# A change to a kernel

A Trainium2 kernel in raw Bass. Each change is traced through the code before it is run; then its result is given, and at the end why.

## The inputs

From the reference program:

~~~python
D_MODEL = 1024
BATCH = 1
SEQ = 256
DEPTH = 2
GRID_W = 64
N_EVEN = (DEPTH + 1) // 2
N_ODD = DEPTH // 2
D_FF = 4 * D_MODEL
NORM_EPS = 1e-6
SSD_HEAD_DIM = 64
SSD_WIDTH = D_MODEL
SSD_HEADS = SSD_WIDTH // SSD_HEAD_DIM
SSD_GROUPS = 2
SSD_STATE = 128
SSD_CONV = 5
SSD_CHUNK = 128
SSD_CONV_CH = SSD_WIDTH + 2 * SSD_GROUPS * SSD_STATE
NA_HEAD_DIM = 64
NA_WIDTH = D_MODEL
NA_HEADS = NA_WIDTH // NA_HEAD_DIM
NA_KH_MAX = 8
NA_KW = 16
AB_IN = SSD_WIDTH + SSD_CONV_CH + 2 * SSD_HEADS + 3 * NA_WIDTH
AB_MIX = SSD_WIDTH + NA_WIDTH
ML_HEADS = 8
ML_DV = 2 * D_MODEL // ML_HEADS
ML_DK = ML_DV // 2
ML_CHUNK = 128
ML_WIDTH = ML_HEADS * ML_DV
ML_QK = ML_HEADS * ML_DK
ML_IN = 2 * ML_QK + 2 * ML_WIDTH + 4 * ML_HEADS
_first_inputs = first_inputs
_narrow_inputs = first_inputs
MEM_LEN = 256
D_FF_2 = 2816
FFN_RES = 0.5
EPS = 1e-6
MIX_W = D_MODEL
CONV_W = D_MODEL // 4
CONV_LEN = 3
HG_HEAD_DIM = 64
HG_W = 3 * D_MODEL // 8
HG_HEADS = HG_W // HG_HEAD_DIM
CHUNK = 64
def setup_inputs(seed=0):
    out = dict(first_inputs(seed))
    for name, value in second_inputs(seed + 1).items():
        if name != "x":
            out[name + "_2"] = value
    return out
def setup_inputs(seed=0):
    import zlib
    import numpy as np
    out = dict(_drawn_inputs(seed))
    spreads = {}
    factors = {'ffn1_norm_2': 4.512,
     'conv_b_2': 5.649,
     'hgrn_lb_logits_2': 8.0,
     'hgrn_norm_2': 6.655,
     'rwkv_a0_2': 3.425,
     'rwkv_k_k_2': 8.0,
     'rwkv_ln_w_2': 8.0,
     'rwkv_ln_b_2': 8.0,
     'xattn_norm_2': 8.0,
     'mem_norm_2': 8.0,
     'ffn2_norm_2': 6.203,
     'final_norm_2': 2.806}
    for name, (base, spread) in spreads.items():
        noise = np.random.default_rng([zlib.crc32(name.encode()), seed]).standard_normal(out[name].shape)
        drawn = base * np.exp(spread * noise) if base else spread * noise
        out[name] = jnp.asarray(drawn.astype(out[name].dtype))
    for name, factor in factors.items():
        out[name] = (out[name] * factor).astype(out[name].dtype)
    return out
~~~

## The kernel

This version passes the check below. Parts that the changes do not touch are left out, as marked.

~~~python
import concourse.bass as bass
from concourse import mybir
F32 = mybir.dt.float32
I32 = mybir.dt.int32
ALU = mybir.AluOpType
ACT = mybir.ActivationFunctionType
AX = mybir.AxisListType
P = 128
L = 256
TB = L // P
D = 1024
DB = D // P
FF = 4 * D
NEG = -1.0e30
EPS = 1e-6
R = 4
SLOT = 4096
SSD_H, SSD_P = 16, 64
CONV_B = 12
NA_H, NA_D, GW, KH = 16, 64, 64, 4
ML_H, ML_DV = 8, 256
ADA_T = 6 * D // 512
ADA_0 = 4
POS_ZX = [4, 6, 8, 10, 12]
POS_DT = 14
POS_QK = [16, 18, 20, 21]
POS_V = [22, 23]
POS_AOUT = 36
POS_MLP = [40, 73]
POS_MQK = 56
POS_MG = POS_MQK + 4
POS_MVO = POS_MG + 1
POS_MOUT = POS_MVO + 8
POS_C = 89
C_TILES = 52
EV_ZX, EV_DT, EV_QK, EV_V = 0, 5, 6, 10
EV_MLP = [12, 33]
EV_MQK = 20
EV_MG = 24
EV_MVO = 25
EV_C = 41
O_F1, O_F1O, O_MIX, O_K, O_MO, O_V, O_Q, O_WO, O_F2, O_F2O = 0, 11, 17, 25, 27, 29, 31, 33, 35, 46
E_F1, E_MIX, E_K, E_V, E_Q, E_F2, C_EVS = 0, 11, 19, 21, 23, 25, 36
FB = 22
PACK = {}
# ... lines 46 to 49 left out
PACK_LB = 83
PACK_N = 89
LEVELS = (128, 64, 32, 16, 8, 4, 2, 1)
RW_C = 0.606531
HP = 3
PE_MARKS = [f"level{m}" for m in LEVELS[:-2]] + ["tokens"] + [f"level{m}" for m in LEVELS[-2:]] + \
# ... lines 56 to 61 left out
ACT_MARKS = ["lb_exp", "hg_exp", "hg_k", "hg_ln", "exp128", "exp64", "exp32", "hg_g", "att2_evac", "exp16", "exp8",
# ... lines 63 to 65 left out
DVE_MARKS = ["lb_arg", "hg_in", "hg_mix", "diff128", "diff64", "qk128", "diff32", "qk64", "diff16", "qk32",
# ... lines 67 to 72 left out
def loaded(pos):
    gated = lambda q: q >= POS_C and ((q - POS_C) % C_TILES < O_F1O or O_F2 <= (q - POS_C) % C_TILES < O_F2O)
    return 16 * sum(2 if gated(q) else 1 for q in range(pos % R, pos + 1, R))
def pos_ada(l, t):
    return 24 + t if l == 1 else t if t < ADA_0 else 2 * t - 3
def ada_on_vector(l, t):
    return t >= ADA_0 if l == 0 else t % 2 == 0
class Marks:
    def __init__(self, sem, names):
        self.sem, self.names, self.k = sem, list(names), 0
    def at(self, name, l):
        return l * len(self.names) + self.names.index(name) + 1
    def done(self, ins, name):
        assert self.names[self.k % len(self.names)] == name, (self.names[self.k % len(self.names)], name)
        self.k += 1
        ins.then_inc(self.sem, 1)
def build(nc, ctx, a, out):
    def sb(name, shape, dt=F32):
        return nc.alloc_sbuf_tensor(name, shape, dt)
    s = {}
    def sem(*names):
        for n in names:
            s[n] = nc.alloc_semaphore(n)
    sem("const", "packs", "pack_zero", "small", "x_in", "cols_T", "cols", "cond",
        "dve_chain", "act_chain", "pool_chain", "mod_in",
        "ada_ev", "ada_sum", "mod_rows", "mod_T", "coef", "gain_in", "gate_bc", "gate_done",
        "x_ready", "ssq", "y_ssq", "y_half", "xn_ready", "xn_T", "hT_act", "hT_dve",
        "ev_act", "ev_dve", "hid",
        "bias_mm", "bias_ev",
        "dt_ln", "U_ready", "U_T", "U_cols", "alog_e",
        "conv", "conv_silu", "z_silu", "X_T", "X_ev", "CB", "ss_arg", "ss_exp", "ss_M", "ss_y", "y_gated",
        "y_sq", "y_sum", "y_rs", "y_ssd",
        "na_s", "na_max", "na_exp", "na_p", "na_pT", "na_pT_ev", "na_o", "na_y",
        "gate_small", "perm", "g_IF", "g_neg", "g_ln", "g_rows2", "g_T", "g_cols", "head_gain",
        "o_sig", "o_gain", "ml_arg", "ml_S", "ml_exp", "ml_M", "ml_num", "ml_h", "ml_rs", "ml_y", "ml_yT",
        "ml_yT_act", "ml_yT_dve",
        "stored")
    sem("masks", "c_packs", "c_lowrank", "c_cols_T", "c_cols", "mem_in", "mem_ss", "mem_xn", "mem_T", "memT_act",
        "memT_dve", "final_in", "pe_mix", "act_mix", "dve_mix", "pool_mix", "xa_s", "xa_max", "xa_exp", "xa_p", "xa_pT",
        "xa_pT_act", "xa_pT_dve", "xa_o", "xa_y_act", "xa_y_dve", "out_ready")
    w_loaded = [nc.alloc_semaphore(f"w_loaded{i}") for i in range(R)]
    w_used = [nc.alloc_semaphore(f"w_used{i}") for i in range(R)]
# ... lines 115 to 119 left out
    gains = sb("gains", [P, 2, D])
    modrow = sb("modrow", [P, 3, 512])
    modpack = sb("modpack", [48, P])
    modT = sb("modT", [P, 2, 48])
    coef = sb("coef", [P, 2, 2, DB])
    cols = sb("cols", [P, 248])
    stat = sb("stat", [P, 16])
    ident = sb("ident", [P, P])
    ones = sb("ones", [P, P])
    tri = sb("tri", [P, 2, P])
# ... lines 130 to 135 left out
    ps = nc.alloc_psum_tensor("ps", [P, 8, 512], F32)
    def ring_k(slot, n):
        return ring[:, slot, 0:8 * n].rearrange("p (k n) -> p k n", n=n)
    def ring_o(slot, kb):
        return ring[:, slot, 0:kb * D].rearrange("p (k n) -> p k n", n=D)
# ... lines 141 to 146 left out
    ADA_BANK = [4, 2]
    relu = xn[:, :, :].rearrange("p b (u n) -> p (b u) n", u=2)
    X = xn[:, :, :]
# ... lines 150 to 160 left out
    C_ADAB, C_NG, C_CW, C_CB, C_SN, C_C = 0, 96, 160, 220, 232, 240
# ... lines 162 to 166 left out
    LV_MASK = {m: mk[:, i, :] for i, m in enumerate((1, 2, 4, 8, 16, 32, 64))}
# ... lines 168 to 235 left out
    def rounds(eng, n, body):
        full = n // R
        if full > 1:
            with eng.Fori(0, full) as i:
                for j in range(R):
                    body(j, i, i * R + j)
        rest = range(full * R if full > 1 else 0, n)
        for t in rest:
            body(t, 0, t)
# ... lines 245 to 247 left out
    def _(sp):
        def load(pos, i, dst, src, skip_wait=False):
            if pos >= R or not isinstance(i, int):
                sp.wait_ge(w_used[pos % R], pos // R + i)
            sp.dma_start(dst, src).then_inc(w_loaded[pos % R], 16)
        def cols_tiles(pos, n, w, c0=0):
            rounds(sp, n, lambda j, i, t: load(pos + j, i, ring_k((pos + j) % R, 512),
                                               w[:, :, bass.ds(t * 512 + c0, 512)]))
        def out_tiles(pos, n, w, kblocks=4):
            rounds(sp, n, lambda j, i, t: load(pos + j, i, ring_o((pos + j) % R, 4),
                                               w[:, bass.ds(t * 4, 4), :]))
        for t in range(R):
            load(t, 0, ring_k(t, 512), ada_w[0][:, :, t * 512:t * 512 + 512])
        def one_tile(pos, w, c0, n=512):
            load(pos, 0, ring_k(pos % R, n), w[:, :, c0:c0 + n])
        first = [(pos, w_in, 512 * t) for t, pos in enumerate(POS_ZX)] + [(POS_DT, w_in, 2560, 32)] + \
            [(pos, w_in, QKV0 + 512 * t) for t, pos in enumerate(POS_QK)] + \
            [(pos, w_in, QKV0 + 2048 + 512 * t) for t, pos in enumerate(POS_V)] + \
            [(pos_ada(0, t), ada_w[0], 512 * t) for t in range(ADA_0, ADA_T)]
        for tile in sorted(first, key=lambda f: f[0]):
            one_tile(*tile)
        cols_tiles(pos_ada(1, 0), ADA_T, ada_w[1])
        out_tiles(POS_AOUT, 4, w_outA)
        cols_tiles(POS_MLP[0], 8, w1[0])
# ... lines 272 to 278 left out
        def gated_tiles(pos, w):
            v = w.rearrange("(k p) (g n) -> p k g n", p=P, g=2)
            def one(j, i, t):
                sp.wait_ge(w_used[(pos + j) % R], (pos + j) // R + i)
                for g in range(2):
                    sp.dma_start(ring_k((pos + j) % R, 512)[:, :, 256 * g:256 * g + 256],
                                 v[:, :, g, bass.ds(t * 256, 256)]).then_inc(w_loaded[(pos + j) % R], 16)
            rounds(sp, FB // 2, one)
        def down_tiles(pos, w):
            out_tiles(pos, 5, w)
            load(pos + 5, 0, ring_o((pos + 5) % R, 2), w[:, 20:22, :])
# ... lines 290 to 307 left out
    def _(pool):
        chain = [0]
        def link(ins):
            chain[0] += 1
            ins.then_inc(s["pool_chain"], 1)
            pool.wait_ge(s["pool_chain"], chain[0])
        def keep(t, pattern, base, mult, fill, cmp=ALU.is_ge):
            link(pool.affine_select(out=t, in_=t, compare_op=cmp, fill=fill, base=base, pattern=pattern,
                                    channel_multiplier=mult))
        pool.memset(rpb_pack, 0.0).then_inc(s["pack_zero"], 1)
        pool.wait_ge(s["pack_zero"], 1)
        link(pool.memset(ident[:, :], 0.0))
        link(pool.memset(ones[:, :], 1.0))
        link(pool.memset(Urow[:, :], 0.0))
# ... lines 322 to 326 left out
        link(pool.memset(wmask, 0.0))
        keep(ident[:, :], [[-1, P]], 0, 1, 1.0, ALU.not_equal)
        keep(tri[:, 0, :], [[1, P]], 0, -1, NEG)
        keep(tri[:, 1, :], [[-1, P]], 0, 1, NEG)
        keep(dirs[:, 0:1], [[0, 1]], -16, 1, 1.0)
        keep(dirs[:, 1:2], [[0, 1]], -16, 1, 0.0)
        link(pool.memset(dirsB[:, 0:1], -1.0))
        link(pool.memset(dirsB[:, 1:2], 1.0))
        keep(dirsB[:, 0:1], [[0, 1]], -8, 1, 1.0)
        keep(dirsB[:, 1:2], [[0, 1]], -8, 1, 0.0)
        for half in range(2):
            keep(band[32 * half:32 * half + 31, :], [[1, 191]], -78 - 64 * half, 1, 1.0, ALU.not_equal)
        for half in range(2):
            v = wmask[64 * half:64 * half + 64, :]
            keep(v[:, 0:48], [[1, 48]], 8, -1, NEG)
            keep(v[:, 16:64], [[-1, 48]], 7 - 16, 1, NEG)
        pool.sem_inc(s["const"], 1)
        for l in range(2):
            for c in range(3):
                pool.wait_ge(s["ada_ev"], ADA_T * l + (4 if c == 0 and l == 0 else ADA_T))
                for q in range(4):
                    pool.dma_start(modpack[16 * c + 4 * q:16 * c + 4 * q + 4, :],
                                   modrow[32 * q:32 * q + 1, c, :].rearrange("o (r n) -> o r n", n=P))\
                        .then_inc(s["mod_rows"], 16)
        pool.wait_ge(s["x_ready"], 4)
        pool.memset(mv[:, :, :, 256:257], 1.0).then_inc(s["g_cols"], 1)
        pool.wait_ge(s["o_sig"], 1)
        pool.wait_ge(s["head_gain"], 16)
        for b in range(TB):
            ins = pool.tensor_tensor(mo[:, b, :], mo[:, b, :], xn[:, :, :].rearrange("p b n -> p (b n)"), ALU.mult)
        ins.then_inc(s["o_gain"], 1)
        pool.wait_ge(s["x_ready"], 6)
        for m, t in LV_MASK.items():
            v = t.rearrange("p (i u r) -> p i u r", u=2, r=m)
            link(pool.memset(t, 0.0))
# ... lines 362 to 380 left out
    def _(act):
        chain = [0]
        def link(ins):
            chain[0] += 1
            ins.then_inc(s["act_chain"], 1)
            act.wait_ge(s["act_chain"], chain[0])
        def rsqrt(dst, src, scale):
            link(act.activation(dst, src, ACT.Ln, bias=eps_c[0:dst.shape[0], :], scale=scale))
            return act.activation(dst, dst, ACT.Exp, scale=-0.5)
        def load_mod_bias(l):
            v = a["ada_b"][l].rearrange("(c q n) -> q c n", c=3, q=4)
            for q in range(4):
                act.dma_start(modrow[32 * q:32 * q + 1, :, :], v[q:q + 1]).then_inc(s["mod_in"], 16)
        act.dma_start(packs[0], a["ada_b"].rearrange("l (r n) -> (l r) n", n=P)).then_inc(s["packs"], 16)
        act.dma_start(packs[1][0:64], a["norm_g"].rearrange("l s (r n) -> (l s r) n", n=P)).then_inc(s["packs"], 16)
# ... lines 396 to 412 left out
        for i in range(2):
            act.dma_start(gains[:, i, :], a["norm_g"][0, 1 + 2 * i:2 + 2 * i, :].to_broadcast([P, D]))\
                .then_inc(s["gain_in"], 16)
        act.wait_ge(s["cols"], 1)
        act.activation(cT, cT, ACT.Silu).then_inc(s["cond"], 1)
        def table():
            link(act.activation(stat[:, 12:13], eps_c[:, :], ACT.Sqrt))
        def norm_stats(site, gated=None):
            table()
            for b in range(TB):
                if gated is not None:
                    if b == 0:
                        act.wait_ge(s["y_half"], site)
                    else:
                        act.wait_ge(w_used[gated % R], gated // R + 1)
                    link(act.activation(xn[:, b, :], ps[:, 2 * b:2 * b + 2, :], ACT.Square, accum_out=stat[:, 4 + b:5 + b]))
                    act.activation(stat[:, 6 + b:7 + b], stat[:, 4 + b:5 + b], ACT.Sqrt, bias=eps_c[:, :], scale=1.0 / D)\
                        .then_inc(s["y_ssq"], 1)
                if site == 0:
                    act.wait_ge(s["x_in"], 16)
                else:
                    act.wait_ge(s["x_ready"], 2 * site - 1 + b)
                link(act.activation(xn[:, b, :], x[:, b, :], ACT.Square, accum_out=stat[:, b:b + 1]))
                act.activation(stat[:, 2 + b:3 + b], stat[:, b:b + 1], ACT.Sqrt, bias=eps_c[:, :], scale=1.0 / D)\
                    .then_inc(s["ssq"], 1)
        def norm_out(site, A, B):
            for b in range(2):
                act.wait_ge(s["xn_T"], 4 * site + 2 * b + 1)
                for u in range(2):
                    k = 2 * b + u
                    ins = act.activation(hT[:, k, :], ps[:, 4 + b, u * L:(u + 1) * L], ACT.Identity,
                                         scale=A[:, k:k + 1], bias=B[:, k:k + 1] if B is not None else 0.0)
            ins.then_inc(s["hT_act"], 1)
        def tile_out(pos, ev, dst):
            act.wait_ge(w_used[pos % R], pos // R + 1)
            act.activation(dst, ps[:, 2 * (ev % 2), 0:512], ACT.Copy).then_inc(s["ev_act"], 1)
        def chan(t0, t):
            return pT[:, t0 + 4 * t:t0 + 4 * t + 2, :].rearrange("p b n -> p (b n)")
        norm_stats(0)
        act.wait_ge(s["coef"], 1)
        norm_out(0, coef[:, 0, 0, :], modT[:, 0, 0:8])
        for t in range(5):
            tile_out(POS_ZX[t], EV_ZX + t, chan(0, t))
        act.wait_ge(s["small"], 64)
        act.activation(small[0:32, 2:3], small[0:32, 1:2], ACT.Exp).then_inc(s["alog_e"], 1)
        act.wait_ge(w_used[POS_DT % R], POS_DT // R + 1)
        act.activation(dtw[:, 0, :], ps[0:32, 2 * (EV_DT % 2), 0:L], ACT.Identity, bias=small[0:32, 0:1])\
            .then_inc(s["ev_act"], 1)
        act.wait_ge(s["ev_dve"], EV_DT + 1)
        link(act.activation(dtw[:, 1, :], dtw[:, 1, :], ACT.Exp))
        act.activation(dtw[:, 1, :], dtw[:, 1, :], ACT.Ln, bias=1.0).then_inc(s["dt_ln"], 1)
        for t in range(4):
            tile_out(POS_QK[t], EV_QK + t, chan(20, t))
            if t > 0:
                act.wait_ge(s["conv"], t)
                act.activation(cvT[:, 4 * t - 4:4 * t, :], cvT[:, 4 * t - 4:4 * t, :], ACT.Silu)\
                    .then_inc(s["conv_silu"], 1)
        for t in range(2):
            tile_out(POS_V[t], EV_V + t, v_na[:, 0, 512 * t:512 * t + 512])
        act.wait_ge(s["ev_dve"], EV_ZX + 5)
        act.activation(pT[:, 0:8, :], pT[:, 0:8, :], ACT.Silu).then_inc(s["z_silu"], 1)
        for b in range(2):
            act.wait_ge(s["X_T"], b + 1)
            act.activation(X[:, 0, 512 * b:512 * b + 512], ps[:, 2 + b, :], ACT.Copy).then_inc(s["X_ev"], 1)
        act.wait_ge(s["mod_rows"], 192)
        act.wait_ge(s["gate_done"], 1)
        load_mod_bias(1)
        act.wait_ge(s["U_cols"], 1)
        for i in range(2 * SSD_H):
            h, d = i // 2, i % 2
            r = d * 16 + h
            n0 = L if d == 0 else P
            act.wait_ge(s["ss_arg"], i + 1)
            if i >= 2:
                act.wait_ge(s["ss_M"], i - 1)
            act.activation(ssE[:, i % 2, 0:n0], ps[:, i % 2, 0:n0], ACT.Exp, bias=Ucol[:, 0, 0, r:r + 1])
            act.activation(ssE[:, i % 2, n0:384], ps[:, i % 2, n0:384], ACT.Exp, bias=Ucol[:, 1, 0, r:r + 1])\
                .then_inc(s["ss_exp"], 1)
        act.wait_ge(s["y_gated"], 8)
        act.activation(cvT[:, 0:8, :], pT[:, 0:8, :], ACT.Square).then_inc(s["y_sq"], 1)
        act.wait_ge(s["y_sum"], 1)
        rsqrt(cvT[:, 8, :], ps[:, 4, 0:L], 1.0 / D).then_inc(s["y_rs"], 1)
        def na_probs(h):
            act.wait_ge(s["na_max"], h + 1)
            for b in range(TB):
                ins = act.activation(naS[:, h % 2, b * L:(b + 1) * L], naS[:, h % 2, b * L:(b + 1) * L], ACT.Exp,
                                     bias=naM[:, h % 2, b:b + 1], accum_out=naM[:, h % 2, 2 + b:3 + b])
            ins.then_inc(s["na_exp"], 1)
        def na_transposed(h):
            act.wait_ge(s["na_pT"], h + 1)
            if h >= 1:
                act.wait_ge(s["na_o"], h)
            act.activation(naPT[:, :, :], ps[:, 2 + h % 2, :], ACT.Copy).then_inc(s["na_pT_ev"], 1)
# ... lines 506 to 510 left out
        def mlp_out_act(l):
            def body(j, i, t):
                pos, ev = POS_MLP[l] + j, EV_MLP[l] + j
                act.wait_ge(w_used[pos % R], pos // R + 1 + i)
                act.activation(relu[:, j, :], ps[:, 2 * (ev % 2), :], ACT.Relu).then_inc(s["ev_act"], 1)
            rounds(act, 8, body)
        norm_stats(1, POS_AOUT + 3)
        act.wait_ge(s["coef"], 2)
        norm_out(1, coef[:, 0, 1, :], modT[:, 0, 24:32])
        mlp_out_act(0)
        norm_stats(2, POS_MLP[0] + 15)
        act.wait_ge(s["x_ready"], 4)
        for i in range(2):
            act.dma_start(gains[:, i, :], a["norm_g"][1, 1 + 2 * i:2 + 2 * i, :].to_broadcast([P, D]))\
                .then_inc(s["gain_in"], 16)
        act.dma_start(gate_bias[:, :], a["ml_gate_b"].rearrange("o g h -> (g h) o")).then_inc(s["gate_small"], 16)
        norm_out(2, coef[:, 1, 0, :], modT[:, 1, 0:8])
        act.wait_ge(s["hT_dve"], 3)
        act.dma_start(xn[:, :, :].rearrange("p b n -> p (b n)"), a["ml_head_norm"].to_broadcast([P, 2 * D]))\
# ... lines 530 to 553 left out
        def head_squares(h):
            act.wait_ge(s["ml_h"], 2 * h + 2)
            for b in range(TB):
                ins = act.activation(hid[:, 28 + 3 * b, :], mh[:, b, 256 * h:256 * h + 256], ACT.Square, accum_out=mstat[:, b, h:h + 1])
            link(ins)
        for i in range(2 * ML_H):
# ... lines 560 to 565 left out
            act.activation(mE[:, i % 2, n0:384], ps[:, i % 2, n0:384], ACT.Exp, bias=mcol[:, 1, 0, r:r + 1])\
                .then_inc(s["ml_exp"], 1)
            if i >= 5 and i % 2 == 1:
                head_squares((i - 5) // 2)
        head_squares(6)
# ... lines 571 to 585 left out
        def load_low_rank(l):
            act.dma_start(lowA[0:64], a["rwkv_w2_2"][l]).then_inc(s["c_lowrank"], 16)
            act.dma_start(lowA[64:128], a["rwkv_a2_2"][l]).then_inc(s["c_lowrank"], 16)
            act.dma_start(lowG, a["rwkv_g2_2"][l]).then_inc(s["c_lowrank"], 16)
        load_low_rank(0)
        mlp_out_act(1)
        def gated_out_act(ev0, pos0):
            def body(j, i, t):
                pos, ev = pos0 + j, ev0 + j
                act.wait_ge(w_used[pos % R], pos // R + 1 + i)
                act.activation(relu[:, j % 4, :], ps[:, 2 * (ev % 2), :], ACT.Silu).then_inc(s["ev_act"], 1)
            rounds(act, FB // 2, body)
        def mixer_act(l, p0, e0):
            mark = marks["act"].done
            DV, PV = (lambda n: at["dve"](n, l)), (lambda n: at["pe"](n, l))
            act.wait_ge(s["dve_mix"], DV("lb_arg"))
            mark(act.activation(lbc[:, 1:3, :], lbc[:, 1:3, :], ACT.Exp), "lb_exp")
            def proj_out(t):
                tile_out(p0 + O_MIX + t, e0 + E_MIX + t, flat(cpT[:, 4 * t:4 * t + 2, :]))
            def decay(n):
                m, v = LEVELS[n], (hgD, hgC)[n % 2]
                act.wait_ge(s["dve_mix"], DV(f"diff{m}"))
                mark(act.activation(v, v, ACT.Exp), f"exp{m}")
# ... lines 609 to 762 left out
    def _(pe):
        def weights(pos, i=0):
            pe.wait_ge(w_loaded[pos % R], loaded(pos) + i * (loaded(pos) - loaded(pos - R)) if pos >= R else 16)
        def banks_free(ev, i=0, per=0):
            if ev >= 2 or not isinstance(i, int):
                pe.wait_ge(s["ev_act"], ev - 1 + i * R)
                pe.wait_ge(s["ev_dve"], ev - 1 + i * R)
        def channel_tile(pos, ev, i=0, src=hT, between=None):
            weights(pos, i)
            banks_free(ev, i)
            w = ring_k(pos % R, 512)
            for m in range(4):
                o = ps[:, 2 * (ev % 2) + m // 2, (m % 2) * L:(m % 2 + 1) * L]
                for k in range(DB):
                    last = pe.matmul(o, w[:, k, m * P:(m + 1) * P], src[:, k, :], start=(k == 0), stop=(k == DB - 1))
                if m == 1 and between is not None:
                    between()
            last.then_inc(w_used[pos % R], 1)
        def token_tile(pos, ev, i=0, src=hT, bank=None):
            weights(pos, i)
            if bank is None:
                banks_free(ev, i)
                bank = 2 * (ev % 2)
            w = ring_k(pos % R, 512)
            for b in range(TB):
                for k in range(DB):
                    last = pe.matmul(ps[:, bank + b, :], src[:, k, b * P:(b + 1) * P], w[:, k, :],
                                     start=(k == 0), stop=(k == DB - 1))
            last.then_inc(w_used[pos % R], 1)
        def out_product(pos, n_k, src, ready):
            tiles = (n_k + 3) // 4
            for t in range(tiles):
# ... lines 795 to 797 left out
                for b in range(TB):
                    for kb in range(min(4, n_k - 4 * t)):
                        k = 4 * t + kb
                        for c in range(2):
                            last = pe.matmul(ps[:, 2 * b + c, :], src[:, k, b * P:(b + 1) * P],
                                             w[:, kb, c * 512:(c + 1) * 512], start=(k == 0), stop=(k == n_k - 1))
                    if t == tiles - 1 and b == 0:
                        last.then_inc(s["y_half"], 1)
                last.then_inc(w_used[(pos + t) % R], 1)
        def norm_transposes(site, first=None):
            for b in range(TB):
                pe.wait_ge(s["xn_ready"], 2 * site + b + 1)
                for bank in (0, 2, 1, 3):
                    if first is not None and b == 0:
                        first(bank)
                    for u in range(2):
                        k = 2 * bank + u
                        last = pe.transpose(ps[:, 4 + bank, u * L + b * P:u * L + (b + 1) * P],
                                            xn[:, b, k * P:(k + 1) * P], ident[:, :])
                    if b == 1:
                        last.then_inc(s["xn_T"], 1)
        def hT_ready(site):
            pe.wait_ge(s["hT_act"], site + 1)
            pe.wait_ge(s["hT_dve"], site + 1)
        def ada_tile(l, t):
            pos, n = pos_ada(l, t), 12 * l + t
            if n >= 2:
                pe.wait_ge(s["ada_ev"], n - 1)
            q = 32 * (t % 4)
            o = ps[q:q + 1, ADA_BANK[l] + n % 2, :]
            if ada_on_vector(l, t):
                pe.wait_ge(w_used[pos % R], pos // R + 1)
                pe.matmul(o, ones[:, 0:1], ada_acc[n % 4 // 2 if l else n % 2], start=True, stop=True)\
                    .then_inc(s["ada_sum"], 1)
            else:
                weights(pos)
                w = ring_k(pos % R, 512)
                for k in range(DB):
                    last = pe.matmul(o, cT[:, k:k + 1], w[:, k, :], start=(k == 0), stop=(k == DB - 1))
                last.then_inc(w_used[pos % R], 1)
        def mod_columns(l, n=48):
            pe.wait_ge(s["mod_rows"], 16 * (12 * l + n // 4))
            pe.transpose(ps[:, 4, 0:n], modpack[0:n, :], ident[0:n, 0:n]).then_inc(s["mod_T"], 1)
        def gate_rows(l):
            for i, t in enumerate((4, 5, 10, 11)):
                q, c = 32 * (t % 4), t // 4
                last = pe.matmul(ps[:, i, :], ones[q:q + 1, :], modrow[q:q + 1, c, :], start=True, stop=True)
            last.then_inc(s["gate_bc"], 1)
        def bias_group(g):
            if g >= 2:
                pe.wait_ge(s["bias_ev"], g - 1)
            for u in range(4):
                kc = 4 * g + u
                last = pe.matmul(ps[:, 6 + g % 2, 96 * u:96 * u + 96], band[:, 63 - kc:191 - kc], rpbT,
                                 start=True, stop=True)
            last.then_inc(s["bias_mm"], 1)
        pe.wait_ge(s["const"], 1)
        pe.wait_ge(s["packs"], 16 * (6 + 2 * NA_H))
        o = 0
        for pk in packs:
            n = pk.shape[0]
            pe.transpose(ps[:, 4, o:o + n], pk, ident[0:n, 0:n])
            o += n
        pe.transpose(ps[0:64, 5, 0:96], rpb_pack, ident[0:96, 0:96]).then_inc(s["cols_T"], 1)
        pe.wait_ge(s["cols"], 2)
        pe.wait_ge(s["cond"], 1)
        for g in range(4):
            bias_group(g)
        for t in range(ADA_0):
            ada_tile(0, t)
            bias_group(4 + t)
        mod_columns(0, 16)
        pe.wait_ge(s["coef"], 1)
        norm_transposes(0)
        hT_ready(0)
        for t in range(5):
            channel_tile(POS_ZX[t], EV_ZX + t)
            if t >= 1:
                ada_tile(0, 3 + t)
            if t < 4:
                bias_group(8 + 2 * t)
                bias_group(9 + 2 * t)
        weights(POS_DT)
        banks_free(EV_DT)
        w = ring_k(POS_DT % R, 32)
        for k in range(DB):
            last = pe.matmul(ps[0:32, 2 * (EV_DT % 2), 0:L], w[:, k, :], hT[:, k, :], start=(k == 0), stop=(k == DB - 1))
        last.then_inc(w_used[POS_DT % R], 1)
        ada_tile(0, 8)
        for t in range(4):
# ... lines 888 to 893 left out
        pe.wait_ge(s["ev_dve"], EV_V + 2)
        pe.wait_ge(s["ada_ev"], ADA_T)
        gate_rows(0)
        pe.wait_ge(s["conv_silu"], 3)
# ... lines 898 to 902 left out
        last.then_inc(s["CB"], 1)
        pe.wait_ge(s["gate_done"], 1)
        for b in range(TB):
            for c in range(2):
                for u in range(4):
                    last = pe.transpose(ps[:, (2 + c) if b == 0 else c, u * P:(u + 1) * P],
                                        cvT[:, 4 * c + u, b * P:(b + 1) * P], ident[:, :])
                last.then_inc(s["X_T"], 1)
        pe.wait_ge(s["U_ready"], 2)
        for b in range(TB):
            pe.transpose(ps[:, 5, 64 * b:64 * b + 32], Urow[0:32, b * P:(b + 1) * P], ident[0:32, 0:32])
            last = pe.transpose(ps[:, 5, 64 * b + 32:64 * b + 64], dtw[:, 2, b * P:(b + 1) * P], ident[0:32, 0:32])
        last.then_inc(s["U_T"], 1)
        pe.wait_ge(s["X_ev"], 4)
        mod_columns(0)
        pe.wait_ge(s["coef"], 2)
        def decay_arg(i):
            h, d = i // 2, i % 2
            if i >= 2:
                pe.wait_ge(s["ss_exp"], i - 1)
            sel = ident[:, d * 16 + h:d * 16 + h + 1].to_broadcast([P, P])
            o = ps[:, i % 2, :]
            if d == 0:
                pe.matmul(o[:, 0:L], sel, Urow[:, :], start=True, stop=False, skip_group_check=True)
                pe.matmul(o[:, L:384], sel, Urow[:, P:L], start=False, stop=False, skip_group_check=True)
            else:
                pe.matmul(o[:, 0:P], sel, Urow[:, 0:P], start=True, stop=False, skip_group_check=True)
                pe.matmul(o[:, P:384], sel, Urow[:, :], start=False, stop=False, skip_group_check=True)
            pe.matmul(o[:, 0:P], ident[:, :], tri[:, d, :], start=False, stop=False, skip_group_check=True)
            pe.matmul(o[:, L:384], ident[:, :], tri[:, d, :], start=False, stop=True, skip_group_check=True)\
                .then_inc(s["ss_arg"], 1)
        def ssd_y(i):
            h, d = i // 2, i % 2
            pe.wait_ge(s["ss_M"], i + 1)
            if i % 4 == 0 and i >= 8:
                pe.wait_ge(s["y_gated"], i // 4 - 1)
            rows = slice(64 * (h % 2), 64 * (h % 2) + 64)
# ... lines 940 to 951 left out
        for i in range(2 * SSD_H + 1):
            if i < 2 * SSD_H:
                decay_arg(i)
            if i >= 1:
                ssd_y(i - 1)
            if i < 32 and i % 8 in (1, 4, 6):
                ada_tile(1, t1)
                t1 += 1
# ... lines 960 to 963 left out
        pe.wait_ge(s["y_rs"], 1)
        pe.wait_ge(s["ada_ev"], 24)
        def na_scores(h):
            if h >= 2:
                pe.wait_ge(s["na_max"], h - 1)
            rows = slice(64 * (h % 2), 64 * (h % 2) + 64)
            for b in range(TB):
                last = pe.matmul(ps[:, h % 2, b * L:(b + 1) * L], pT[rows, 20 + h // 2, b * P:(b + 1) * P],
                                 pT[rows, 28 + h // 2, :], start=(b == 0), stop=(b == 1), skip_group_check=True)
            last.then_inc(s["na_s"], 1)
        def na_transposes(h):
            pe.wait_ge(s["na_p"], h + 1)
            if h >= 2:
                pe.wait_ge(s["na_pT_ev"], h - 1)
            for c in range(2):
                for b in range(TB):
                    last = pe.transpose(ps[:, 2 + h % 2, c * L + b * P:c * L + (b + 1) * P],
                                        naS[:, h % 2, b * L + c * P:b * L + (c + 1) * P], ident[:, :])
            last.then_inc(s["na_pT"], 1)
        def na_out(h):
            pe.wait_ge(s["na_pT_ev"], h + 1)
            if h % 2 == 0 and h >= 4:
                pe.wait_ge(s["na_y"], h // 2 - 1)
            rows = slice(64 * (h % 2), 64 * (h % 2) + 64)
            for c in range(2):
                last = pe.matmul(ps[rows, 4 + (h // 2) % 2, 0:L], v_na[:, c, 64 * h:64 * h + 64], naPT[:, c, :],
                                 start=(c == 0), stop=(c == 1))
            last.then_inc(s["na_o"], 1)
# ... lines 992 to 1002 left out
        def mlp(l, site):
            norm_transposes(site)
            hT_ready(site)
            rounds(pe, 8, lambda j, i, t: channel_tile(POS_MLP[l] + j, EV_MLP[l] + j, i))
            pe.wait_ge(s["ev_act"], EV_MLP[l] + 8)
            pe.wait_ge(s["ev_dve"], EV_MLP[l] + 8)
            def ready(t):
                pe.wait_ge(s["hid"], 8 * l + t + 1)
            out_product(POS_MLP[l] + 8, 32, hid, ready)
# ... lines 1012 to 1015 left out
        hT_ready(2)
        pe.wait_ge(s["gate_done"], 2)
        for t in range(4):
            channel_tile(POS_MQK + t, EV_MQK + t)
# ... lines 1020 to 1056 left out
        def ml_scores(h):
            if h >= 2:
                pe.wait_ge(s["ml_M"], 2 * h - 2)
            for b in range(TB):
                last = pe.matmul(ps[:, 2 + h % 2, b * L:(b + 1) * L], mkT[:, h, b * P:(b + 1) * P], mqT[:, h, :],
                                 start=(b == 0), stop=(b == 1), skip_group_check=True)
            last.then_inc(s["ml_S"], 1)
# ... lines 1064 to 1100 left out
        def gated_ffn(pos, ev):
            rounds(pe, FB // 2, lambda j, i, t: channel_tile(pos + j, ev + j, i))
            pe.wait_ge(s["ev_act"], ev + FB // 2)
            pe.wait_ge(s["ev_dve"], ev + FB // 2)
            out_product(pos + FB // 2, FB, hid, lambda t: None)
        def mats(bank, lhsT, rhs, name):
            for n in range(4 * HP):
                i = 6 * (n % 2) + n // 2
                o = ps[:, bank + i // 3, (i % 3) * P:(i % 3 + 1) * P]
                last = pe.matmul(o, lhsT(i), rhs(i), start=True, stop=True)
            marks["pe"].done(last, name)
        def half_mats(bank, h, lhsT, rhs, name):
            for i in range(6 * h, 6 * h + 6):
                o = ps[:, bank + i // 3, (i % 3) * P:(i % 3 + 1) * P]
                last = pe.matmul(o, lhsT(i), rhs(i), start=True, stop=True)
            marks["pe"].done(last, name)
        def head(v):
            return lambda i: v[64 * (i // 6):64 * (i // 6) + 64, i % 6 // 2, (i % 2) * P:(i % 2 + 1) * P]
        def head_sums(col, src, name):
            for j in range(HP):
                last = pe.matmul(psf[:, col + j * L:col + (j + 1) * L], blk, src[:, j, :], start=True, stop=True)
            marks["pe"].done(last, name)
        def memory_transposes(l, first, bank):
            if l == 0:
                pe.wait_ge(s["mem_xn"], 1)
            for i in range(2):
                for u in range(2):
                    k = 2 * (first + i) + u
                    for b in range(TB):
                        last = pe.transpose(ps[:, bank + i, u * L + b * P:u * L + (b + 1) * P],
                                            memn[:, b, k * P:(k + 1) * P], ident[:, :])
                last.then_inc(s["mem_T"], 1)
        def mixer_pe(l, p0, e0):
            mark = marks["pe"].done
            AV, DV = (lambda n: at["act"](n, l)), (lambda n: at["dve"](n, l))
# ... lines 1136 to 1229 left out
            X, XT, N, NT = e(iX), e(iXT), e(iN), e(iNT)
# ... lines 1231 to 1299 left out
        def attention_pe(l, p0, e0):
            for t in range(2):
                token_tile(p0 + O_V + t, e0 + E_V + t, src=memT, bank=4 + 2 * t)
            def bank_free(bank):
                pe.wait_ge(s["ev_act"], e0 + E_V + 1 + bank // 2)
                pe.wait_ge(s["ev_dve"], e0 + E_V + 1 + bank // 2)
            norm_transposes(6 + 4 * l, bank_free)
            hT_ready(6 + 4 * l)
# ... lines 1308 to 1317 left out
            for h in range(4):
                pe.wait_ge(s["xa_p"], 4 * l + h + 1)
                for c in range(2):
                    for b in range(TB):
                        last = pe.transpose(ps[:, h, c * L + b * P:c * L + (b + 1) * P], xP[:, h, b, c * P:(c + 1) * P],
                                            ident[:, :])
                last.then_inc(s["xa_pT"], 1)
            for h in range(4):
# ... lines 1326 to 1336 left out
        for l in range(2):
            p0, e0 = POS_C + C_TILES * l, EV_C + C_EVS * l
            norm_transposes(4 + 4 * l)
            pe.wait_ge(s["x_ready"], 8 + 8 * l)
            pe.transpose(ps[:, 0, 0:PACK_N], packC[l], ident[0:PACK_N, 0:PACK_N]).then_inc(s["c_cols_T"], 1)
            hT_ready(4 + 4 * l)
            pe.wait_ge(s["c_cols"], l + 1)
# ... lines 1344 to 1352 left out
    def _(dve):
        chain = [0]
        def link(ins):
            chain[0] += 1
            ins.then_inc(s["dve_chain"], 1)
            dve.wait_ge(s["dve_chain"], chain[0])
        def tile_out(pos, ev, dst):
            dve.wait_ge(w_used[pos % R], pos // R + 1)
            dve.tensor_copy(dst, ps[:, 2 * (ev % 2) + 1, 0:512]).then_inc(s["ev_dve"], 1)
        def chan(t0, t):
            return pT[:, t0 + 4 * t + 2:t0 + 4 * t + 4, :].rearrange("p b n -> p (b n)")
        def ada_acc_tile(l, t):
            pos, n = pos_ada(l, t), 12 * l + t
            acc = ada_acc[n % 4 // 2 if l else n % 2]
            dve.wait_ge(w_loaded[pos % R], loaded(pos))
            if n >= ADA_0 + 2:
                dve.wait_ge(s["ada_sum"], t - ADA_0 - 1 if l == 0 else ADA_T - ADA_0 - 1 + t // 2)
            w = ring_k(pos % R, 512)
            link(dve.tensor_scalar(acc, w[:, 0, :], cT[:, 0:1], None, ALU.mult))
            for k in range(1, DB):
                ins = dve.scalar_tensor_tensor(acc, w[:, k, :], cT[:, k:k + 1], acc, ALU.mult, ALU.add)
                if k < DB - 1:
                    link(ins)
            ins.then_inc(w_used[pos % R], 1)
        def ada_out(l, t):
            pos, n = pos_ada(l, t), 12 * l + t
            q = 32 * (t % 4)
            if ada_on_vector(l, t):
                dve.wait_ge(s["ada_sum"], t - ADA_0 + 1 if l == 0 else ADA_T - ADA_0 + 1 + t // 2)
            else:
                dve.wait_ge(w_used[pos % R], pos // R + 1)
            if t == 0:
                dve.wait_ge(s["mod_in"], 64 * (l + 1))
            r = modrow[q:q + 1, t // 4, :]
            dve.tensor_tensor(r, ps[q:q + 1, ADA_BANK[l] + n % 2, :], r, ALU.add).then_inc(s["ada_ev"], 1)
        def bias_out(g):
            dve.wait_ge(s["bias_mm"], g + 1)
            dve.tensor_tensor(biasf[:, :, :].rearrange("p h (x c) -> p (h x) c", x=6)[:, :, 4 * g:4 * g + 4],
                              ps[:, 6 + g % 2, 0:384].rearrange("p (c y) -> p y c", c=4),
                              wmask[:, 4 * g:4 * g + 4].unsqueeze(1).to_broadcast([P, 96, 4]),
                              ALU.add).then_inc(s["bias_ev"], 1)
        def mod_coefs(l, first, norms):
            dve.wait_ge(s["mod_T"], l + 1 + (first > 0 or l > 0))
            last = 16 if norms == (0,) else 48
            link(dve.tensor_copy(modT[:, l, first:last], ps[:, 4, first:last]))
            for n in norms:
                g = cols[:, C_NG + 32 * l + 16 * n:C_NG + 32 * l + 16 * n + 8]
                ins = dve.scalar_tensor_tensor(coef[:, l, n, :], modT[:, l, 24 * n + 8:24 * n + 16], 1.0, g,
                                               ALU.add, ALU.mult)
            ins.then_inc(s["coef"], 1)
        def gate_gains(l):
            dve.wait_ge(s["gate_bc"], l + 1)
            dve.wait_ge(s["gain_in"], 32 * (l + 1))
            for i in range(4):
                g = gains[:, i // 2, (i % 2) * 512:(i % 2) * 512 + 512]
                ins = dve.tensor_tensor(g, ps[:, i, :], g, ALU.mult)
            ins.then_inc(s["gate_done"], 1)
        def normalise(site, b):
            dve.wait_ge(s["ssq"], 2 * site + b + 1)
            link(dve.reciprocal(stat[:, 2 + b:3 + b], stat[:, 2 + b:3 + b]))
            dve.tensor_scalar(xn[:, b, :], x[:, b, :], stat[:, 2 + b:3 + b], None, ALU.mult).then_inc(s["xn_ready"], 1)
        def gated_site(site, pos, g):
            for b in range(TB):
                dve.wait_ge(s["y_ssq"], 2 * (site - 1) + b + 1)
                link(dve.reciprocal(stat[:, 6 + b:7 + b], stat[:, 6 + b:7 + b]))
                link(dve.scalar_tensor_tensor(xn[:, b, :], ps[:, 2 * b:2 * b + 2, :].rearrange("p c n -> p (c n)"),
                                              stat[:, 6 + b:7 + b], gains[:, g, :], ALU.mult, ALU.mult))
                dve.tensor_tensor(x[:, b, :], x[:, b, :], xn[:, b, :], ALU.add).then_inc(s["x_ready"], 1)
                normalise(site, b)
        def norm_out(site, A, B):
            for b in range(2, 4):
                dve.wait_ge(s["xn_T"], 4 * site + 2 * (b - 2) + 2)
                for u in range(2):
                    k = 2 * b + u
                    o, i = hT[:, k, :], ps[:, 4 + b, u * L:(u + 1) * L]
                    if B is None:
                        ins = dve.tensor_scalar(o, i, A[:, k:k + 1], None, ALU.mult)
                    else:
                        ins = dve.tensor_scalar(o, i, A[:, k:k + 1], B[:, k:k + 1], ALU.mult, ALU.add)
            ins.then_inc(s["hT_dve"], 1)
        dve.wait_ge(s["cols_T"], 1)
        dve.tensor_copy(cols[:, 0:248], ps[:, 4, 0:248]).then_inc(s["cols"], 1)
        dve.tensor_copy(rpbT, ps[0:64, 5, 0:96]).then_inc(s["cols"], 1)
        for g in range(4):
            bias_out(g)
        for t in range(ADA_0):
            ada_out(0, t)
            bias_out(4 + t)
        for b in range(TB):
            normalise(0, b)
        mod_coefs(0, 0, (0,))
        norm_out(0, coef[:, 0, 0, :], modT[:, 0, 0:8])
        for t in range(5):
            ada_acc_tile(0, 4 + t)
            tile_out(POS_ZX[t], EV_ZX + t, chan(0, t))
            if t >= 1:
                ada_out(0, 3 + t)
            if t < 4:
                bias_out(8 + 2 * t)
                bias_out(9 + 2 * t)
        dve.wait_ge(s["alog_e"], 1)
        dve.tensor_scalar(small[0:32, 2:3], small[0:32, 2:3], -1.0, None, ALU.mult)
        dve.wait_ge(s["ev_act"], EV_DT + 1)
        dve.scalar_tensor_tensor(dtw[:, 1, :], dtw[:, 0, :], -1.0, dtw[:, 0, :], ALU.mult, ALU.min)\
            .then_inc(s["ev_dve"], 1)
        ada_acc_tile(0, 9)
        ada_out(0, 8)
        def conv_block(j):
            u, o = pT[:, 8 + j, :], cvT[:, j, :]
            tap = lambda d: cols[:, C_CW + 12 * d + j:C_CW + 12 * d + j + 1]
            link(dve.tensor_scalar(o, u, tap(2), cols[:, C_CB + j:C_CB + j + 1], ALU.mult, ALU.add))
            for d in (0, 1, 3, 4):
                k = d - 2
                lo, hi = max(0, -k), L - max(0, k)
                ins = dve.scalar_tensor_tensor(o[:, lo:hi], u[:, lo + k:hi + k], tap(d), o[:, lo:hi], ALU.mult, ALU.add)
                if d < 4:
                    link(ins)
            return ins
# ... lines 1471 to 1505 left out
        for i in range(2 * SSD_H):
# ... lines 1507 to 1517 left out
            if i % 8 in (1, 4, 6):
                if t1 == 0:
                    ada_acc_tile(1, 0)
                ada_out(1, t1)
                if t1 % 2 == 1 and t1 < 11:
                    ada_acc_tile(1, t1 + 1)
                t1 += 1
# ... lines 1525 to 1535 left out
        def na_bias(h):
            dve.wait_ge(s["na_s"], h + 1)
            if h >= 2:
                dve.wait_ge(s["na_pT"], h - 1)
            for b in range(TB):
                x0 = 64 * (2 - 2 * b)
                ins = dve.scalar_tensor_tensor(naS[:, h % 2, b * L:(b + 1) * L], ps[:, h % 2, b * L:(b + 1) * L],
                                               NA_D ** -0.5, biasf[:, h, x0:x0 + L], ALU.mult, ALU.add)
            link(ins)
            dve.tensor_reduce(naM[:, h % 2, 0:2], naS[:, h % 2, :].rearrange("p (b n) -> p b n", b=2), AX.X, ALU.max,
                              negate=True).then_inc(s["na_max"], 1)
        def na_normalise(h):
            dve.wait_ge(s["na_exp"], h + 1)
            link(dve.reciprocal(naM[:, h % 2, 2:4], naM[:, h % 2, 2:4]))
            for b in range(TB):
                v = naS[:, h % 2, b * L:(b + 1) * L]
                ins = dve.tensor_scalar(v, v, naM[:, h % 2, 2 + b:3 + b], None, ALU.mult)
            ins.then_inc(s["na_p"], 1)
        def na_pair(j):
            dve.wait_ge(s["na_o"], 2 * j + 2)
            dve.tensor_copy(hid[:, 8 + j, :], ps[:, 4 + j % 2, 0:L]).then_inc(s["na_y"], 1)
# ... lines 1557 to 1564 left out
        def mlp_out_dve(l):
            def body(j, i, t):
                pos, ev = POS_MLP[l] + j, EV_MLP[l] + j
                dve.wait_ge(w_used[pos % R], pos // R + 1 + i)
                half = [hid[:, bass.ds(t * 4 + 2 * u, 2), :].rearrange("p b n -> p (b n)") for u in range(2)]
                dve.tensor_scalar(half[1], ps[:, 2 * (ev % 2) + 1, :], 0.0, None, ALU.max).then_inc(s["ev_dve"], 1)
                dve.wait_ge(s["ev_act"], EV_MLP[l] + 1 + t)
                dve.tensor_tensor(half[0], relu[:, j, :], relu[:, j, :], ALU.mult)
                dve.wait_ge(s["ev_dve"], EV_MLP[l] + 1 + t)
                dve.tensor_tensor(half[1], half[1], half[1], ALU.mult).then_inc(s["hid"], 1)
            rounds(dve, 8, body)
# ... lines 1576 to 1583 left out
        for w in range(2):
            for d in range(2):
                c = 16 * d + 8 * w
                dve.tensor_copy(perm[:, w, 8 * d:8 * d + 8], ident[0:32, c:c + 8]).then_inc(s["perm"], 1)
        dve.wait_ge(s["ev_act"], EV_MG + 1)
        dve.wait_ge(s["ev_dve"], EV_MG)
# ... lines 1590 to 1616 left out
        def ml_weights(i):
            h, d = i // 2, i % 2
            n0, t0 = (L, P) if d == 0 else (P, 0)
            dve.wait_ge(s["ml_exp"], i + 1)
            if d == 0:
                dve.wait_ge(s["ml_S"], h + 1)
            if i >= 2:
                dve.wait_ge(s["ml_num"], i - 1)
            e, m, sc = mE[:, i % 2, :], mM[:, i % 2, :], ps[:, 2 + h % 2, :]
            dve.scalar_tensor_tensor(m[:, 0:n0], sc[:, 0:n0], P ** -0.5, e[:, 0:n0], ALU.mult, ALU.mult)
            dve.scalar_tensor_tensor(m[:, n0:384], sc[:, L + t0:2 * L], P ** -0.5, e[:, n0:384], ALU.mult, ALU.mult)\
                .then_inc(s["ml_M"], 1)
# ... lines 1629 to 1667 left out
        def gated_out_dve(ev0):
            def body(j, i, t):
                ev = ev0 + j
                dve.wait_ge(s["ev_act"], ev + 1 + i * R)
                dve.tensor_tensor(hid[:, bass.ds(t * 2, 2), :].rearrange("p b n -> p (b n)"), relu[:, j % 4, :],
                                  ps[:, 2 * (ev % 2) + 1, :], ALU.mult).then_inc(s["ev_dve"], 1)
            rounds(dve, FB // 2, body)
# ... lines 1675 to 1694 left out
        def mixer_dve(l, p0, e0):
# ... lines 1696 to 1701 left out
            def proj_out(t):
                tile_out(p0 + O_MIX + t, e0 + E_MIX + t, lin(cpT[:, 4 * t + 2:4 * t + 4, :]))
# ... lines 1704 to 1760 left out
            E = (hgD, hgC)
            halves = lambda v, m: lin(v).rearrange("p (i u r) -> p i u r", u=2, r=m)
            def diff(n):
                m = LEVELS[n]
                b, o = halves(hgB, m), halves(E[n % 2], m)
                if n >= 2:
                    dve.wait_ge(s["dve_mix"], own(f"qk{LEVELS[n - 2]}"))
                mid = b[:, :, 0, m - 1:m].to_broadcast([P, HP * L // (2 * m), m])
                dve.tensor_tensor(o[:, :, 1, :], b[:, :, 1, :], mid, ALU.subtract)
                mark(dve.tensor_tensor(o[:, :, 0, :], mid, b[:, :, 0, :], ALU.subtract), f"diff{m}")
            def att(m, bank):
                dve.wait_ge(s["pe_mix"], PV(f"level{m}"))
                if m < 64:
                    dve.wait_ge(s["dve_mix"], own(f"att{2 * m or 1}"))
                mask = LV_MASK[m] if m else ident[:, :]
                mark(dve.copy_predicated(four(hgAtt), every(i32(mask)), mats(bank)), f"att{m}")
            diff(0)
            def operands(n):
                m = LEVELS[n]
                if n >= 2:
                    dve.wait_ge(s["pe_mix"], PV(f"level{LEVELS[n - 2]}"))
                dve.wait_ge(s["act_mix"], AV(f"exp{m}"))
                e = halves(E[n % 2], m)
                dve.tensor_tensor(halves(hgQ[n % 2], m)[:, :, 1, :], halves(qT, m)[:, :, 1, :], e[:, :, 1, :], ALU.mult)
                mark(dve.tensor_tensor(halves(hgK[n % 2], m)[:, :, 0, :], halves(kT, m)[:, :, 0, :], e[:, :, 0, :],
                                       ALU.mult), f"qk{m}")
# ... lines 1787 to 1974 left out
def kernel(**inputs):
# ... lines 1976 to 1981 left out
    for name in inputs:
        v = np.ascontiguousarray(inputs[name])
        arrays["in_" + name] = v
        aps[name] = nc.dram_tensor("in_" + name, v.shape, mybir.dt.from_np(v.dtype), kind="ExternalInput").ap()
    out = nc.dram_tensor("out_x", (1, L, D), F32, kind="ExternalOutput").ap()
# ... lines 1987 to 1991 left out
~~~

## The check

Each version is built for the chip and then run in the instruction-level simulator with its race detector on. The run must end, and the outputs must be finite and agree with the reference within bounds. A version can fail by a data race, a semaphore race, a deadlock, NaN or inf, wrong values, a read of memory that it has not written, or a refusal by the build. The simulator fills memory that was never written with NaN and refuses most reads of bytes that still belong to an earlier tile. The race detector takes semaphore waits and drains, with what follows from them, as order. Queue order serves between TensorE's matmuls and transposes, except in the row-tile case below; on another engine it does not order a compute instruction's write after an earlier compute instruction's read, whatever the distance. It also counts as data races, when nothing orders them, two engines on one PSUM bank and 32-partition quadrant, reads included; two matmuls from different row tiles of one tiling mode into one bank and quadrant; and two Pool instructions in which different Q7 cores both read or both write the same 16 partitions, the cores being counted from each operand's start partition. A wait on an engine's compute instruction covers its earlier compute instructions. Most reads of SBUF or PSUM bytes last written under another tensor's name are refused, padding included.

## Change 1, to the kernel above

~~~diff
--- before.py
+++ after.py
@@ -95,7 +95,7 @@
             s[n] = nc.alloc_semaphore(n)
     sem("const", "packs", "pack_zero", "small", "x_in", "cols_T", "cols", "cond",
         "dve_chain", "act_chain", "pool_chain", "mod_in",
-        "ada_ev", "ada_sum", "mod_rows", "mod_T", "coef", "gain_in", "gate_bc", "gate_done",
+        "ada_ev", "ada_sum", "mod_rows", "mod_first", "mod_T", "coef", "gain_in", "gate_bc", "gate_done",
         "x_ready", "ssq", "y_ssq", "y_half", "xn_ready", "xn_T", "hT_act", "hT_dve",
         "ev_act", "ev_dve", "hid",
         "bias_mm", "bias_ev",
@@ -342,8 +342,8 @@
             keep(v[:, 16:64], [[-1, 48]], 7 - 16, 1, NEG)
         pool.sem_inc(s["const"], 1)
         for l in range(2):
-            for c in range(3):
-                pool.wait_ge(s["ada_ev"], ADA_T * l + (4 if c == 0 and l == 0 else ADA_T))
+            pool.wait_ge(s["ada_ev"], ADA_T * (l + 1))
+            for c in range(1 - l, 3):
                 for q in range(4):
                     pool.dma_start(modpack[16 * c + 4 * q:16 * c + 4 * q + 4, :],
                                    modrow[32 * q:32 * q + 1, c, :].rearrange("o (r n) -> o r n", n=P))\
@@ -449,6 +449,10 @@
         def chan(t0, t):
             return pT[:, t0 + 4 * t:t0 + 4 * t + 2, :].rearrange("p b n -> p (b n)")
         norm_stats(0)
+        act.wait_ge(s["ada_ev"], ADA_0)
+        for q in range(4):
+            act.dma_start(modpack[4 * q:4 * q + 4, :], modrow[32 * q:32 * q + 1, 0, :].rearrange("o (r n) -> o r n", n=P))\
+                .then_inc(s["mod_first"], 16)
         act.wait_ge(s["coef"], 1)
         norm_out(0, coef[:, 0, 0, :], modT[:, 0, 0:8])
         for t in range(5):
@@ -474,7 +478,8 @@
         for b in range(2):
             act.wait_ge(s["X_T"], b + 1)
             act.activation(X[:, 0, 512 * b:512 * b + 512], ps[:, 2 + b, :], ACT.Copy).then_inc(s["X_ev"], 1)
-        act.wait_ge(s["mod_rows"], 192)
+        act.wait_ge(s["mod_first"], 64)
+        act.wait_ge(s["mod_rows"], 128)
         act.wait_ge(s["gate_done"], 1)
         load_mod_bias(1)
         act.wait_ge(s["U_cols"], 1)
@@ -835,9 +840,12 @@
                 for k in range(DB):
                     last = pe.matmul(o, cT[:, k:k + 1], w[:, k, :], start=(k == 0), stop=(k == DB - 1))
                 last.then_inc(w_used[pos % R], 1)
-        def mod_columns(l, n=48):
-            pe.wait_ge(s["mod_rows"], 16 * (12 * l + n // 4))
-            pe.transpose(ps[:, 4, 0:n], modpack[0:n, :], ident[0:n, 0:n]).then_inc(s["mod_T"], 1)
+        def mod_columns(l, n=48, bank=4):
+            if n == 16:
+                pe.wait_ge(s["mod_first"], 64)
+            else:
+                pe.wait_ge(s["mod_rows"], 16 * (12 * l + 8))
+            pe.transpose(ps[:, bank, 0:n], modpack[0:n, :], ident[0:n, 0:n]).then_inc(s["mod_T"], 1)
         def gate_rows(l):
             for i, t in enumerate((4, 5, 10, 11)):
                 q, c = 32 * (t % 4), t // 4
@@ -866,9 +874,8 @@
         for t in range(ADA_0):
             ada_tile(0, t)
             bias_group(4 + t)
-        mod_columns(0, 16)
-        pe.wait_ge(s["coef"], 1)
         norm_transposes(0)
+        mod_columns(0, 16, 0)
         hT_ready(0)
         for t in range(5):
             channel_tile(POS_ZX[t], EV_ZX + t)
@@ -1394,7 +1401,7 @@
         def mod_coefs(l, first, norms):
             dve.wait_ge(s["mod_T"], l + 1 + (first > 0 or l > 0))
             last = 16 if norms == (0,) else 48
-            link(dve.tensor_copy(modT[:, l, first:last], ps[:, 4, first:last]))
+            link(dve.tensor_copy(modT[:, l, first:last], ps[:, 4 if last == 48 else 0, first:last]))
             for n in norms:
                 g = cols[:, C_NG + 32 * l + 16 * n:C_NG + 32 * l + 16 * n + 8]
                 ins = dve.scalar_tensor_tensor(coef[:, l, n, :], modT[:, l, 24 * n + 8:24 * n + 16], 1.0, g,
@@ -1441,6 +1448,7 @@
         for b in range(TB):
             normalise(0, b)
         mod_coefs(0, 0, (0,))
+        dve.wait_ge(s["coef"], 1)
         norm_out(0, coef[:, 0, 0, :], modT[:, 0, 0:8])
         for t in range(5):
             ada_acc_tile(0, 4 + t)
~~~

### Trace

1. The hunks, in order.
   - A semaphore `mod_first` is added.
   - Pool: the l=0 chunk loop becomes c = 1, 2 and l=1 stays c = 0, 1, 2, each behind one wait on `ada_ev` of 12 or 24.
   - ACT: after `norm_stats(0)` it waits for `ada_ev` 4, then issues four DMAs modrow[.., 0, ..] -> modpack rows 0..15 on `mod_first`.
   - ACT: before `load_mod_bias(1)` it waits for `mod_first` 64 and `mod_rows` 128, not 192.
   - PE: `mod_columns` gets a bank argument and new wait counts. The first call moves behind `norm_transposes(0)`, goes to bank 0, and PE's wait on `coef` 1 is removed.
   - DVE: `mod_coefs` reads bank 0 when `last` is 16 and bank 4 otherwise. A wait on `coef` 1 precedes `norm_out(0)`.

2. Semaphore arithmetic. `mod_first` gets 4 * 16 = 64 in all, and both its waits ask for 64, the full total, so no partial DMA count can satisfy them. For l=0 `mod_rows` gets 2 * 4 * 16 = 128, and `16 * (12*0 + 8)` = 128. For l=1 it adds 3 * 4 * 16 = 192, giving 320, and `16 * (12 + 8)` = 320. Can l=1 increments fill the wait for 128? The l=1 DMAs need `ada_ev` 24. The DVE instructions behind that need PE's `ada_tile(1, ...)`, which stands after `mod_columns(0)` and its wait for 128. The `ada_out(1, 0)` at their head also needs `mod_in` 128, which `load_mod_bias(1)` supplies after ACT's own wait for 128. Both waits are therefore passed before a later increment exists. The Trainium skill's DMA page warns about in-flight DMAs sharing a semaphore; here each wait is for the complete total so far.

3. Data of the new DMAs. `ada_out(0, t)` for t = 0..3 writes `modrow[32*t, 0, :]`, since q = 32 * (t % 4) and t // 4 = 0, and each increments `ada_ev`. At 4, all four source rows are complete. Each DMA moves 512 values from one partition into four rows of 128: rows 0..3, 4..7, 8..11, 12..15. That is the shape Pool used for c = 0. DVE's later `ada_out(0, 4)` writes c = 1, disjoint from the source.

4. Who overwrites the DMA's source or destination? `load_mod_bias(1)` overwrites modrow, and `act.wait_ge(s["mod_first"], 64)` stands before it; chunks 1 and 2 are covered by `mod_rows` 128, and the gate matmuls' reads by `gate_done`. Pool's l=0 DMAs write modpack rows 16..47, not 0..15. Pool's l=1 chunk 0 writes rows 0..15 after `ada_ev` 24; that follows PE's l=1 products, which follow both PE's wait on `mod_first` and the transposes of `mod_columns(0)`. The later 48-row transpose has rows 0..15 from `mod_first`, which PE passed earlier, and rows 16..47 from `mod_rows` 128.

5. PE's removed wait on `coef`. `norm_transposes(0)` writes banks 4..7. Before it, `ada_tile(0, 0..3)` used banks 4 and 5, and `bias_group(4..7)` used 6 and 7, all read by DVE. Could DVE still be reading bank 7 in `bias_out(7)`, or bank 5 in `ada_out(0, 3)`, when the transposes begin? The first transpose waits for `xn_ready` 1, incremented by DVE's `tensor_scalar` in `normalise(0, 0)`. DVE's program has `ada_out(0, 3)`, `bias_out(7)`, then `normalise`. By the check's rule a wait on an engine's compute instruction covers its earlier compute instructions, so all those reads are finished, as is the `cols` copy from bank 4. ACT has read no PSUM by then in the printed lines: `norm_stats(0)` has `gated` None and squares x from SBUF.

6. Bank 0. PE transposes modpack[0:16] into ps[:, 0, 0:16] with a 16 x 16 identity: output 128 partitions by 16 columns. DVE's `mod_coefs(0, 0, (0,))` has `last` = 16, waits for `mod_T` 1, and copies from bank 0 with matching columns. Meanwhile ACT may read bank 4 for `norm_out`, a different bank. The next PE write to bank 0 is `channel_tile(POS_ZX[0], 0)`, for which `banks_free(0)` waits for nothing. Does that overwrite the copy? `hT_ready(0)` waits for `hT_dve` 1, incremented by DVE after the copy. It also waits for `hT_act`. This write is ordered. Row tiles of different height do not meet in bank 0 unordered either, since the channel matmuls start after those waits.

7. The transposes' readers. PE's order is banks 4, 6, 5, 7 for b = 1, giving `xn_T` 1, 2, 3, 4. ACT waits for 1 and 3 (banks 4, 5), DVE for 2 and 4 (banks 6, 7). While ACT reads bank 4, PE is writing 6, 5, 7 or 0. This first `mod_columns` call no longer touches bank 4, so it cannot clobber the first eight-block result.

8. The coefficients. Formerly DVE's `xn_T` wait implied `coef`, through PE. Now `xn_T` can be reached before the coefficients exist. ACT keeps `act.wait_ge(s["coef"], 1)`; DVE receives `dve.wait_ge(s["coef"], 1)`, after the increment by its own `scalar_tensor_tensor`. The modT copy precedes that with `link`, which waits for completion. Both scale and bias are therefore visible.

9. Deadlock search. ACT at `ada_ev` 4 needs DVE's `ada_out(0, 3)`, which needs PE's tile 3, which needs `cond` from ACT; ACT issued that before `norm_stats`. DVE then needs `ssq` 1 and 2, also issued by ACT before its wait. PE needs `xn_ready` 2, then `mod_first`; DVE needs `mod_T`; ACT needs `coef`. The chain runs forward with no cycle. Pool's wait for 12 at l=0 depends on PE's and DVE's tiles 4..11, which need `mod_first` but none of Pool's DMAs.

10. Second `mod_coefs` use for layer 0 and the layer 1 use: the default `mod_columns` writes bank 4, and `last` = 48 selects bank 4. Those DVE calls are in left-out lines; the default path is unchanged except for the count. `mod_T` still becomes 1, 2, 3.

11. Legality. The DMAs are SBUF to SBUF on ACT's queue, no cast. Printed semaphore names number below the 256 on the core, of which some are reserved. No tensor grows.

12. Weighing: no fault follows from the printed lines. The riskiest accesses are the early norm transposes into banks 4..7, closed by `pe.wait_ge(s["xn_ready"], 2 * site + b + 1)`, and the bank 0 reuse, closed by `pe.wait_ge(s["hT_dve"], site + 1)`. The forecast is that the version passes.

Verdict before the run: it passes the check (chance of passing: 92 in 100).

### Result

The version passed the check.

## Why change 1 passed

A near version failed with a data race:

~~~text
RaceCondition: Single-core race (core 0)
READ(coef) without proper synchronization with prior op WRITE(coef) which is DVE instruction #20, but this READ is only synchronized with DVE instructions through #19.
Prior Instruction I-8771 : DVE TensorScalarPtr wait:S[dve_chain]>=3 out=[dt.float32@coef_set:[[32, 128], [1, 8]]] in=[dt.float32@modT_set+8:[[96, 128], [1, 8]], 1, dt.float32@cols_set+96:[[248, 128], [1, 8]]] op0=AluOpType.add reverse0=False op1=AluOpType.mult reverse1=False apply_transpose=False is_tensor_scalar_addr=False is_scalar_tensor_tensor=True is_tensor_tensor_scan=False negate_second_output=False  update:S[coef]++1
[cut]
~~~

From that version to this one:

~~~diff
--- before.py
+++ after.py
@@ -96,5 +96,5 @@
     sem("const", "packs", "pack_zero", "small", "x_in", "cols_T", "cols", "cond",
         "dve_chain", "act_chain", "pool_chain", "mod_in",
-        "ada_ev", "ada_sum", "mod_rows", "mod_T", "coef", "gain_in", "gate_bc", "gate_done",
+        "ada_ev", "ada_sum", "mod_rows", "mod_first", "mod_T", "coef", "gain_in", "gate_bc", "gate_done",
         "x_ready", "ssq", "y_ssq", "y_half", "xn_ready", "xn_T", "hT_act", "hT_dve",
         "ev_act", "ev_dve", "hid",
@@ -453,5 +453,5 @@
         for q in range(4):
             act.dma_start(modpack[4 * q:4 * q + 4, :], modrow[32 * q:32 * q + 1, 0, :].rearrange("o (r n) -> o r n", n=P))\
-                .then_inc(s["mod_rows"], 16)
+                .then_inc(s["mod_first"], 16)
         act.wait_ge(s["coef"], 1)
         norm_out(0, coef[:, 0, 0, :], modT[:, 0, 0:8])
@@ -479,5 +479,6 @@
             act.wait_ge(s["X_T"], b + 1)
             act.activation(X[:, 0, 512 * b:512 * b + 512], ps[:, 2 + b, :], ACT.Copy).then_inc(s["X_ev"], 1)
-        act.wait_ge(s["mod_rows"], 192)
+        act.wait_ge(s["mod_first"], 64)
+        act.wait_ge(s["mod_rows"], 128)
         act.wait_ge(s["gate_done"], 1)
         load_mod_bias(1)
@@ -841,5 +842,8 @@
                 last.then_inc(w_used[pos % R], 1)
         def mod_columns(l, n=48, bank=4):
-            pe.wait_ge(s["mod_rows"], 16 * (12 * l + n // 4))
+            if n == 16:
+                pe.wait_ge(s["mod_first"], 64)
+            else:
+                pe.wait_ge(s["mod_rows"], 16 * (12 * l + 8))
             pe.transpose(ps[:, bank, 0:n], modpack[0:n, :], ident[0:n, 0:n]).then_inc(s["mod_T"], 1)
         def gate_rows(l):
@@ -1445,4 +1449,5 @@
             normalise(0, b)
         mod_coefs(0, 0, (0,))
+        dve.wait_ge(s["coef"], 1)
         norm_out(0, coef[:, 0, 0, :], modT[:, 0, 0:8])
         for t in range(5):
~~~

The place most easily broken is `coef` as read by DVE's `norm_out`. The change deletes PE's `pe.wait_ge(s["coef"], 1)` before `norm_transposes(0)`. In the kernel before the change, `xn_T` could rise only after PE had seen `coef`, so DVE's wait on `xn_T` also covered DVE's own coefficient write. After the deletion `xn_T` implies DVE's instructions only through the two `normalise` calls.

The near version lacks `dve.wait_ge(s["coef"], 1)`. It also counts ACT's first DMAs on `mod_rows`, which the printed message does not name. Its message names the write: the DVE TensorScalarPtr I-8771, out `coef_set`, `update:S[coef]++1`, DVE instruction #20, while the read is covered only through #19. That fits the `modT` copy, whose `link` makes `dve_chain` 3 after two linked reciprocals. The reader is cut off; it is likely the first `tensor_scalar` of DVE's `norm_out`, since ACT's `norm_out` still has its own `coef` wait.

The deciding rule is that queue order on DVE does not make a same-engine write visible to a following read. The race detector enforces it, and the Trainium skill's VectorE page states it: a [P,1] scalar operand produced by the preceding instruction was measured stale without a semaphore. The added wait restores the order. How the near version behaves on a chip is not run.

The trace in hindsight. The forecast was right. Step 8 decided it: the old `xn_T` wait implied `coef` through PE, and the new DVE wait replaces that.

Step 6 is false in "Meanwhile ACT may read bank 4": ACT first waits for `coef` 1, which DVE increments after its bank 0 copy. Step 7 is false in "While ACT reads bank 4, PE is writing 6, 5, 7 or 0": `coef` needs `mod_T` 1, so PE has finished all those transposes, and bank 0's next writes wait for `hT_ready(0)`. Both conclusions stand.

Step 10 rested partly on left-out DVE calls; the pass settles them for the simulator.

To carry over. When a wait on one engine is deleted to start work earlier, list every reader on other engines that got its order through that wait, including a DVE read of DVE's own small scalar operand, and check that each still has a wait that covers the write, direct or through another engine, or an explicit drain.
